# A change to a kernel

A Trainium2 kernel in Tile for eight cores. Each change is traced through the code before it is run; then its result is given, and at the end why.

## The inputs

From the reference program:

~~~python
D_MODEL = 1024
BATCH = 1
SEQ = 256
DEPTH = 2
GRID_W = 64
CTX_LEN = 256
NA_HEADS = 8
NA_HEAD_DIM = 64
NA_KH = 8
NA_KW = 16
NA_W = NA_HEADS * NA_HEAD_DIM
MLA_HEADS = 8
MLA_NOPE = 64
MLA_ROPE = 32
MLA_V = 64
MLA_Q_LORA = 256
MLA_KV_LORA = 128
MLA_OUT_W = MLA_HEADS * MLA_V
ROPE_THETA = 10000.0
Q_BLOCK = 128
MIX_W = NA_W + MLA_OUT_W
IN_COLS = 3 * NA_W + MLA_Q_LORA + MLA_KV_LORA + MLA_ROPE
SPLITS = [NA_W, 2 * NA_W, 3 * NA_W, 3 * NA_W + MLA_Q_LORA, 3 * NA_W + MLA_Q_LORA + MLA_KV_LORA]
POOL_WINDOWS = (2, 4, 8, 16)
POOL_GROUPS = len(POOL_WINDOWS)
POOL_GROUP = D_MODEL // POOL_GROUPS
FFN_DIM = 2816
N_EXPERTS = 8
TOP_K = 2
EXPERT_DIM = 3584
N_ATTN_LAYERS = (DEPTH + 1) // 2
N_POOL_LAYERS = DEPTH // 2
DEEPNORM_ALPHA = (2 * DEPTH) ** 0.25
DEEPNORM_BETA = (8 * DEPTH) ** -0.25
LN_EPS = 1e-5
RMS_EPS = 1e-6
kernel_name = 'hybrid_na_mla_pool_moe_trunk'
~~~

The reference program's inputs, by name, type and shape, before any split over the cores:

~~~text
x: bfloat16 [1, 256, 1024]
c: bfloat16 [1, 1024]
ctx: bfloat16 [1, 256, 1024]
c_ctx: bfloat16 [1024]
mod_w: bfloat16 [2, 1024, 6144]
mod_b: bfloat16 [2, 6144]
ln1_g: bfloat16 [2, 1024]
ln1_b: bfloat16 [2, 1024]
ln2_g: bfloat16 [2, 1024]
ln2_b: bfloat16 [2, 1024]
attn_w_in: bfloat16 [1, 1024, 1952]
na_rel_bias: bfloat16 [1, 8, 15, 31]
mla_q_norm: bfloat16 [1, 256]
mla_w_q_up: bfloat16 [1, 256, 768]
mla_kv_norm: bfloat16 [1, 128]
mla_w_kv_up: bfloat16 [1, 128, 1024]
attn_w_out: bfloat16 [1, 1024, 1024]
ffn_w_gate: bfloat16 [1, 1024, 2816]
ffn_w_up: bfloat16 [1, 1024, 2816]
ffn_w_down: bfloat16 [1, 2816, 1024]
pool_w: bfloat16 [1, 4, 256, 256]
pool_scale: bfloat16 [1, 1024]
moe_router: bfloat16 [1, 1024, 8]
moe_w_gate: bfloat16 [1, 8, 1024, 3584]
moe_w_up: bfloat16 [1, 8, 1024, 3584]
moe_w_down: bfloat16 [1, 8, 3584, 1024]
~~~

## The kernel

This version passes the check below. Parts that the changes do not touch are left out, as marked.

~~~python
import numpy as np
import ml_dtypes
import concourse.bass as bass
from concourse import mybir
F32 = mybir.dt.float32
BF = mybir.dt.bfloat16
I32 = mybir.dt.int32
U32 = mybir.dt.uint32
ACT = mybir.ActivationFunctionType
ALU = mybir.AluOpType
AX = mybir.AxisListType
ALL = ("core_a", "core_b", "hbm")
GROUPS = [list(range(8))]
ALPHA = 4 ** 0.25
BIG = -1.0e30
def input_shard_spec():
    return {
        "c": (None, ALL),
        "c_ctx": (ALL,),
        "mod_w": (None, ALL, None),
        "na_rel_bias": (None, ALL, None, None),
        "mla_w_q_up": (None, None, ALL),
# ... lines 23 to 29 left out
    }
def _tables():
    t = np.arange(256)
    inv = 1.0 / (10000.0 ** (np.arange(8, dtype=np.float32) / np.float32(8)))
# ... lines 34 to 70 left out
    return tq, tk, fold, mask, cnt
def _norm_t(nc, i, ptiles, sums, pst, sb, ident, pT):
    p = ptiles[i]
    ri = sb([128, 1])
    nc.vector.reciprocal(ri[:], sums[i][:])
    nc.vector.tensor_scalar(out=p[:], in0=p[:], scalar1=ri[:], scalar2=None, op0=ALU.mult)
    ptp = pst([128, 4, 128], BF)
    for kt in range(4):
        nc.tensor.transpose(ptp[:, kt, :], p[:, 128 * kt:128 * kt + 128], ident[:])
    dst = pT[:, i // 2, :, 128 * (i % 2):128 * (i % 2) + 128]
    if i % 2:
        nc.scalar.copy(dst, ptp[:])
    else:
        nc.vector.tensor_copy(dst, ptp[:])
def kernel(tc, ins, outs):
# ... lines 86 to 89 left out
    ident_d = nc.inline_tensor(np.eye(128).astype(bf), name="ident")
    flip_d = nc.inline_tensor(np.ascontiguousarray(np.eye(128)[::-1]).astype(bf), name="flip")
# ... lines 92 to 94 left out
    mask_d = nc.inline_tensor(np.ascontiguousarray(mask_np).astype(bf), name="namask")
# ... lines 96 to 98 left out
    io8_d = nc.inline_tensor(np.tile(np.arange(8, dtype=np.float32), (16, 1)), name="io8")
    io256_d = nc.inline_tensor(np.arange(1, 257).astype(bf).reshape(1, 256), name="io256")
    io512_d = nc.inline_tensor(np.arange(1, 513, dtype=np.float32).reshape(1, 512), name="io512")
    with (
        tc.sbuf_pool(name="const", bufs=1) as cp,
        tc.sbuf_pool(name="bw", bufs=1) as bp,
        tc.sbuf_pool(name="work", bufs=1) as kp,
        tc.sbuf_pool(name="moe", bufs=3) as ep,
        tc.tile_pool(name="psb", bufs=1, space=bass.MemoryType.PSUM) as psb,
        tc.tile_pool(name="ps", bufs=4, space=bass.MemoryType.PSUM) as ps,
    ):
        pid = nc.partition_id()
        uid = [0]
        early = tc.sbuf_pool(name="early", bufs=1)
        wp = early.__enter__()
        cur = [wp]
        def sb(shape, dt=F32, pool=None, name=None):
            uid[0] += 1
            return (pool or cur[0]).tile(shape, dt, name=name or f"t{uid[0]}")
        def pst(shape, dt=F32):
            return ps.tile(shape, dt, name="g")
        mm = nc.tensor.matmul
        def gather(send, pat, recv, alltoall=False):
            with tc.collective(replica_groups=GROUPS, shared_outs=[recv], sems=1) as cc:
                (r,) = cc.sems
                kw = {"rearrange": pat} if alltoall else {"repeat": pat}
                inc = cc.remote_dma_broadcast_einops(recv, send, remote_sem=r, **kw)
                cc.wait_inc(r, inc, acquire=[recv])
# ... lines 127 to 131 left out
        m0 = wp.tile([128, 2048], BF, name="m0")
        ld(out=m0[:, 0:1024], in_=ins["mod_w"][0, :, 0:1024])
        ld(out=m0[:, 1024:2048], in_=ins["mod_w"][0, :, 1024:2048])
        xown = wp.tile([64, 1024], BF, name="xown")
        ld(out=xown[0:32, :], in_=ins["x"][0, bass.ds(pid * 32, 32), :])
        ld(out=xown[32:64, :], in_=ins["ctx"][0, bass.ds(pid * 32, 32), :])
        ident = cp.tile([128, 128], BF, name="ident_s")
# ... lines 139 to 142 left out
        wlat = wp.tile([128, 8, 416], BF, name="wlat")
        for h in range(2):
            ld(out=wlat[:, 4 * h:4 * h + 4, :], in_=w_in[:, 4 * h:4 * h + 4, 1536:1952])
        tkt = cp.tile([64, 64], F32, name="tkt")
        ld(out=tkt[:], in_=tk_d[bass.ds(pid, 1), :, :].rearrange("a p f -> p (a f)"))
        fold = cp.tile([64, 128], F32, name="fold_s")
        ld(out=fold[:], in_=fold_d[:])
        prow2 = sb([75, 128], BF)
        ld(out=prow2[72:74, :], in_=ins["mla_q_norm"].rearrange("l (k p) -> (l k) p", p=128))
        ld(out=prow2[74:75, :], in_=ins["mla_kv_norm"][:, :])
        for i, nm in enumerate(("ln1_g", "ln1_b", "ln2_g", "ln2_b")):
# ... lines 154 to 156 left out
        wts = {}
        def then(out_, in_):
            steps.append((ld, out_, in_))
        def release(n, after=None):
            if after is not None:
                jk = sb([1, 1], after.dtype, pool=kp)
                ld(out=jk[:], in_=after)
            for _ in range(n):
                if steps:
                    f, o_, i_ = steps.pop(0)
                    f(out=o_, in_=i_)
        xtok = wp.tile([128, 4, 1024], BF, name="xtok")
# ... lines 169 to 172 left out
        wna = wp.tile([128, 8, 3, 64], BF, name="wna")
        for j in range(3):
            then(wna[:, :, j, :], w_in[:, :, bass.ds(pid * 64 + 512 * j, 64)])
        wq = wp.tile([128, 2, 128], BF, name="wq")
        then(wq[:, :, 0:96], ins["mla_w_q_up"][0].rearrange("(k p) c -> p k c", p=128))
        wkv = wp.tile([128, 128], BF, name="wkv")
        then(wkv[:], ins["mla_w_kv_up"][0])
        tq = cp.tile([128, 256], F32, name="tq_s")
        then(tq[:], tq_d[:])
        namask = cp.tile([128, 2, 256], BF, name="namask_s")
        then(namask[:], mask_d[:])
        nab = wp.tile([128, 2, 256], BF, name="nab")
# ... lines 185 to 189 left out
        flip = cp.tile([128, 128], BF, name="flip_s")
        then(flip[:], flip_d[:])
        N_E1 = len(steps)
        m1 = wp.tile([128, 4096], BF, name="m1")
        m2 = wp.tile([128, 6144], BF, name="m2")
# ... lines 195 to 198 left out
        wo = bp.tile([128, 1024], BF, name="wo")
        for j in range(2):
            then(wo[64 * j:64 * j + 64, :], ins["attn_w_out"][0, bass.ds(pid * 64 + 512 * j, 64), :])
        fg = bp.tile([128, 8, 352], BF, name="fg")
        fu = bp.tile([128, 8, 352], BF, name="fu")
# ... lines 204 to 207 left out
        cnt = cp.tile([128, 128], F32, name="cnt_s")
        then(cnt[:], cnt_d[bass.ds(pid, 1), :, :].rearrange("a p f -> p (a f)"))
        fd = bp.tile([128, 3, 1024], BF, name="fd")
# ... lines 211 to 213 left out
        pw = bp.tile([128, 4, 2, 256], BF, name="pw")
        then(pw[:], ins["pool_w"][0].rearrange("g (k p) c -> p g k c", p=128))
        rw = bp.tile([128, 8, 8], BF, name="rw")
        then(rw[:], ins["moe_router"][0].rearrange("(k p) e -> p k e", p=128))
        tri = cp.tile([128, 128], BF, name="tri_s")
        then(tri[:], tri_d[:])
        id8 = cp.tile([8, 8], F32, name="id8_s")
        then(id8[:], id8_d[:])
        io8 = cp.tile([16, 8], F32, name="io8_s")
        then(io8[:], io8_d[:])
        io256 = cp.tile([128, 256], BF, name="io256_s")
        then(io256[:], io256_d[:].to_broadcast([128, 256]))
        io512 = cp.tile([128, 512], F32, name="io512_s")
        then(io512[:], io512_d[:].to_broadcast([128, 512]))
        lnr = cp.tile([128, 2, 128], BF, name="lnr")
        for i, nm in enumerate(("ln2_g", "ln2_b")):
            then(lnr[:, i, :], ins[nm][1:2, bass.ds(pid * 128, 128)].to_broadcast([128, 128]))
        grow, brow = lnr[:, 0, :], lnr[:, 1, :]
        N_Y = len(steps) - N_E1 - N_E2
        def load_expert(e):
            pool_e = lp if e in (3, 4) else ep
            wgu = pool_e.tile([128, 2, 8, 448], BF, name="wgu")
            wd = pool_e.tile([128, 4, 1024], BF, name="wd")
            wts[e] = (wgu, wd)
            nc.gpsimd.memset(wd[0:64, 3, :], 0.0)
            for i, nm in enumerate(("moe_w_gate", "moe_w_up")):
                src = ins[nm][0, e].rearrange("(k p) c -> p k c", p=128)
                for hf in range(2):
                    then(wgu[:, i, 4 * hf:4 * hf + 4, :], src[:, 4 * hf:4 * hf + 4, :])
            dsrc = ins["moe_w_down"][0, e]
            for t in range(3):
                then(wd[:, t, :], dsrc[128 * t:128 * t + 128, :])
            then(wd[64:128, 3, :], dsrc[384:448, :])
        ones = cp.tile([128, 128], BF, name="ones")
        nc.vector.memset(ones[:], 1.0)
        onesm = cp.tile([128, 3, 128], BF, name="onesm")
        for i, n in enumerate((1024, 256, 128)):
            nc.vector.memset(onesm[:, i, :], 1.0 / n)
        onesf = cp.tile([128, 8], F32, name="onesf")
        nc.vector.memset(onesf[:], 1.0)
        eps6 = cp.tile([128, 1], F32, name="eps6")
# ... lines 255 to 261 left out
        s4 = sb([128, 4], BF)
# ... lines 263 to 273 left out
        release(N_E1, after=e1r[0:1, 0, 0:1])
# ... lines 275 to 277 left out
        xo = kp.tile([128, 8, 64], BF, name="xo")
        nc.vector.tensor_copy(xo[:], pxo[:])
        pt1 = pst([128, 96], BF)
        nc.tensor.transpose(pt1[:], prow1[:], ident[0:96, 0:96])
        mb = sb([128, 96], pool=kp)
        nc.vector.tensor_copy(mb[:], pt1[:])
        for o in (8, 32, 56, 80):
            nc.vector.tensor_scalar(out=mb[:, o:o + 8], in0=mb[:, o:o + 8], scalar1=1.0, scalar2=None, op0=ALU.add)
        pt2 = pst([128, 76], BF)
        nc.tensor.transpose(pt2[:, 0:75], prow2[:], ident[0:75, 0:75])
        par = sb([128, 75], pool=kp)
        nc.vector.tensor_copy(par[:], pt2[:, 0:75])
        def lnp(i, l):
            return par[:, 16 * i + 8 * l:16 * i + 8 * l + 8]
        gqk = par[:, 72:75]
        wkr = wp.tile([128, 8, 64], BF, name="wkr")
        nc.gpsimd.tensor_copy(wkr[:, :, 0:32], wlat[:, :, 384:416])
        for g in range(2):
            for h in range(2):
# ... lines 297 to 300 left out
        nc.vector.tensor_tensor(md[:], md[:], mb[:, 0:16].unsqueeze(1).to_broadcast([128, 2, 16]), ALU.add)
        def bc(v, n=32):
            return v.unsqueeze(2).to_broadcast([128, 8, n])
        ho = sb([128, 8, 64])
        hhi = sb([128, 8, 64], BF)
        hlo = sb([128, 8, 64], BF)
        for s in range(2):
            sl = slice(32 * s, 32 * s + 32)
            nc.vector.tensor_tensor(ho[:, :, sl], xo[:, :, sl], bc(md[:, s, 8:16]), ALU.mult)
            nc.vector.tensor_tensor(ho[:, :, sl], ho[:, :, sl], bc(md[:, s, 0:8]), ALU.add)
            nc.scalar.copy(hhi[:, :, sl], ho[:, :, sl])
        for s in range(2):
            sl = slice(32 * s, 32 * s + 32)
            nc.vector.tensor_tensor(hlo[:, :, sl], ho[:, :, sl], hhi[:, :, sl], ALU.subtract)
        pq = pst([128, 2, 32])
        for m in range(2):
            for i, hh in enumerate((hhi, hlo)):
                for k in range(8):
                    mm(pq[:, m, :], lhsT=wlat[:, k, 128 * m:128 * m + 128], rhs=hh[:, k, 0:32],
                       start=(k == 0 and i == 0), stop=(k == 7 and i == 1))
        pkv = pst([128, 64])
        pkr = pst([64, 64])
        for i, hh in enumerate((hhi, hlo)):
            for k in range(8):
                mm(pkv[:], lhsT=wlat[:, k, 256:384], rhs=hh[:, k, :], start=(k == 0 and i == 0), stop=(k == 7 and i == 1))
        sq = sb([128, 128], BF)
        nc.scalar.activation(sq[:, 0:64], pq[:].rearrange("p a b -> p (a b)"), ACT.Square)
        nc.scalar.activation(sq[:, 64:128], pkv[:], ACT.Square)
        for i, hh in enumerate((hhi, hlo)):
            for k in range(8):
                mm(pkr[:], lhsT=wkr[:, k, :], rhs=hh[:, k, :], start=(k == 0 and i == 0), stop=(k == 7 and i == 1))
        pss = pst([128, 96])
        for m in range(2):
            mm(pss[:, 0:32], lhsT=onesm[:, 1, :], rhs=sq[:, 32 * m:32 * m + 32], start=(m == 0), stop=(m == 1))
        mm(pss[:, 32:96], lhsT=onesm[:, 2, :], rhs=sq[:, 64:128], start=True, stop=True)
        rs = sb([128, 96])
        nc.scalar.activation(rs[:], pss[:], ACT.Ln, bias=eps6[:])
        nc.scalar.activation(rs[:], rs[:], ACT.Exp, scale=-0.5)
        trk = sb([64, 64])
        nc.vector.tensor_tensor(trk[:], pkr[:], tkt[:], ALU.mult)
        lat = sb([128, 192])
        for m in range(2):
            nc.vector.scalar_tensor_tensor(lat[:, 32 * m:32 * m + 32], pq[:, m, :], gqk[:, m:m + 1], rs[:, 0:32], ALU.mult, ALU.mult)
        nc.vector.scalar_tensor_tensor(lat[:, 64:128], pkv[:], gqk[:, 2:3], rs[:, 32:96], ALU.mult, ALU.mult)
        pfold = pst([128, 64])
        mm(pfold[:], lhsT=fold[:], rhs=trk[:], start=True, stop=True)
        nc.scalar.copy(lat[:, 128:192], pfold[:])
        e2 = sb([128, 384], BF)
        nc.vector.tensor_copy(e2[:, 0:192], lat[:])
        nc.vector.tensor_tensor(e2[:, 192:384], lat[:], e2[:, 0:192], ALU.subtract)
        xT = wp.tile([128, 8, 512], BF, name="xT")
        for t in range(4):
# ... lines 353 to 359 left out
        hT = wp.tile([128, 8, 512], BF, name="hT")
        lg = sb([128, 8, 384], BF)
        gather(e2[:], "R p f -> S p R f", lg[:])
        release(N_E2, after=lg[0:1, 0, 0:1])
        for s in range(2):
            for k in range(8):
                sl = slice(256 * (1 - s), 256 * (1 - s) + 256)
                if k % 4 == 3:
                    nc.scalar.activation(hT[:, k, sl], xT[:, k, sl], ACT.Identity,
                                         scale=md[:, s, 8 + k:9 + k], bias=md[:, s, k:k + 1])
                else:
                    nc.vector.tensor_scalar(out=hT[:, k, sl], in0=xT[:, k, sl], scalar1=md[:, s, 8 + k:9 + k],
                                            scalar2=md[:, s, k:k + 1], op0=ALU.mult, op1=ALU.add)
        for g in range(2):
            for h in range(2):
                nc.vector.tensor_copy(wq[:, :, 96 + 16 * g + 8 * h:104 + 16 * g + 8 * h],
                                      wq[:, :, 64 + 16 * g + 8 * (1 - h):72 + 16 * g + 8 * (1 - h)])
        pqa = pst([64, 256])
        for k in range(8):
            mm(pqa[:], lhsT=wna[:, k, 0, :], rhs=hT[:, k, 256:512], start=(k == 0), stop=(k == 7))
        qa = sb([64, 256], BF)
        nc.scalar.mul(qa[:], pqa[:], 0.125)
        pka = pst([64, 512])
        for k in range(8):
            mm(pka[:], lhsT=wna[:, k, 1, :], rhs=hT[:, k, :], start=(k == 0), stop=(k == 7))
        ka = sb([64, 512], BF)
        nc.vector.tensor_copy(ka[:], pka[:])
        scs = psb.tile([128, 4, 512], F32, name="yps")
        for t in range(2):
            mm(scs[:, t, :], lhsT=qa[:, 128 * t:128 * t + 128], rhs=ka[:], start=True, stop=False)
            mm(scs[:, t, 256:512], lhsT=flip[:], rhs=nab[:, t, :], start=False, stop=False)
            mm(scs[:, t, 256:512], lhsT=ident[:], rhs=namask[:, t, :], start=False, stop=True)
        pqm = pst([128, 256])
        n = 0
        for k in range(2):
            for o in (0, 192):
                mm(pqm[:].rearrange("p (r t) -> p r t", r=8), lhsT=wq[:, k, :], rhs=lg[:, :, o + 32 * k:o + 32 * k + 32],
                   start=(n == 0), stop=(n == 3))
                n += 1
        pkn = pst([64, 512])
        for i, o in enumerate((64, 256)):
            mm(pkn[:].rearrange("p (r t) -> p r t", r=8), lhsT=wkv[:, 0:64], rhs=lg[:, :, o:o + 64], start=(i == 0), stop=(i == 1))
        qf = sb([128, 256])
        nc.vector.tensor_tensor(qf[:], pqm[:], tq[:], ALU.mult)
        qhi = sb([128, 256], BF)
        nc.vector.tensor_copy(qhi[:], qf[:])
        qlo = sb([128, 256], BF)
        nc.vector.tensor_tensor(qlo[:], qf[:], qhi[:], ALU.subtract)
        khi = sb([128, 512], BF)
        klo = sb([128, 512], BF)
        nc.gpsimd.tensor_copy(khi[64:128, :].rearrange("p (r t) -> p r t", r=8), lg[64:128, :, 128:192])
        nc.gpsimd.tensor_copy(klo[64:128, :].rearrange("p (r t) -> p r t", r=8), lg[64:128, :, 320:384])
        nc.scalar.copy(khi[0:64, :], pkn[:])
        nc.vector.tensor_tensor(klo[0:64, :], pkn[:], khi[0:64, :], ALU.subtract)
        pva = pst([128, 4, 64])
        for t in range(4):
            for k in range(8):
                mm(pva[:, t, :], lhsT=hT[:, k, 128 * t:128 * t + 128], rhs=wna[:, k, 2, :], start=(k == 0), stop=(k == 7))
        for t in range(2):
            sl = slice(128 * t, 128 * t + 128)
            mm(scs[:, 2 + t, :], lhsT=qhi[:, sl], rhs=khi[:], start=True, stop=False)
            mm(scs[:, 2 + t, :], lhsT=qlo[:, sl], rhs=khi[:], start=False, stop=False)
            mm(scs[:, 2 + t, :], lhsT=qhi[:, sl], rhs=klo[:], start=False, stop=True)
        pvb = pst([128, 4, 64])
        for t in range(8):
            b = 64 * (t % 2)
            mm(pvb[b:b + 64, t // 2, :], lhsT=lg[:, t, 64:128], rhs=wkv[:, 64:128], start=True, stop=True)
        pr = pst([128, 80, 4])
        for b in range(80):
            wsrc = m1[:, 128 * b:128 * b + 128] if b < 32 else m2[:, 128 * (b - 32):128 * (b - 32) + 128]
            mm(pr[:, b, :], lhsT=wsrc, rhs=s4[:], start=True, stop=True)
        pT = sb([128, 2, 4, 256], BF)
        va = sb([128, 4, 64], BF)
        vb = sb([128, 4, 64], BF)
        ptiles, sums = [], []
        for i in range(4):
            nm = sb([128, 1])
            nc.vector.tensor_reduce(nm[:], scs[:, i, :], AX.X, ALU.max, negate=True)
            p = sb([128, 512], BF)
            ssum = sb([128, 1])
            nc.scalar.activation(p[:], scs[:, i, :], ACT.Exp, bias=nm[:], accum_out=ssum[:])
            if i == 0:
                nc.scalar.copy(va[:], pva[:])
            if i == 1:
                nc.scalar.copy(vb[:], pvb[:])
            ptiles.append(p)
            sums.append(ssum)
            if i:
                _norm_t(nc, i - 1, ptiles, sums, pst, sb, ident, pT)
        _norm_t(nc, 3, ptiles, sums, pst, sb, ident, pT)
        po = pst([128, 256])
        for h, v in enumerate((va, vb)):
            for kt in range(4):
                mm(po[64 * h:64 * h + 64, :], lhsT=v[:, kt, :], rhs=pT[:, h, kt, :], start=(kt == 0), stop=(kt == 3))
        oT = sb([128, 256], BF, pool=kp)
        nc.vector.tensor_copy(oT[:], po[:])
        prS = sb([128, 80])
        nc.scalar.copy(prS[:], pr[:, :, 2])
        e1b = sb([128, 80])
        nc.vector.tensor_tensor(e1b[:], pr[:, :, 0], prS[:], ALU.add)
        e1br = sb([128, 8, 80])
        gather(e1b[:], "R p f -> S p R f", e1br[:])
        mv = sb([128, 80], pool=kp)
        def modv(l, ch):
            o = ch * 8 - 16 if l == 0 else 32 + ch * 8
            return mv[:, o:o + 8]
        def rs_send(yps):
            ya = [cur[0].tile([128, 8, 4, 32], BF, name=f"ysend{h}") for h in range(2)]
            yr_ = [cur[0].tile([128, 8, 128], BF, name=f"yrecv{h}") for h in range(2)]
            for h in range(2):
                src = yps[:, 4 * h:4 * h + 4, :].rearrange("p f (d t) -> p f d t", d=8)
                dst = ya[h][:].rearrange("p d f t -> p f d t")
                if h:
                    nc.scalar.copy(dst, src)
                else:
                    nc.vector.tensor_copy(dst, src)
            with tc.collective(replica_groups=GROUPS, shared_outs=[yr_[0][:], yr_[1][:]], sems=1) as cc:
                (r,) = cc.sems
                inc = 0
                for h in range(2):
                    inc += cc.remote_dma_broadcast_einops(yr_[h][:], ya[h][:].rearrange("p d f t -> p d (f t)"), remote_sem=r,
                                                          rearrange="R P S F -> S P R F")
                cc.wait_inc(r, inc, acquire=[yr_[0][:], yr_[1][:]])
            return yr_
        def rs_sum(yr_):
            py = pst([128, 8, 32])
            for h in range(2):
                for r in range(8):
                    mm(py[:, 4 * h:4 * h + 4, :].rearrange("p f t -> p (f t)"), lhsT=ident[:], rhs=yr_[h][:, r, :], start=(r == 0), stop=(r == 7))
            return py
        def fuse(gain, beta, sc, sh):
            gb = sb([128, 2, 8], pool=kp)
            nc.gpsimd.tensor_tensor(gb[:, 0, :], gain, sc, ALU.mult)
            nc.gpsimd.tensor_tensor(gb[:, 1, :], beta, sc, ALU.mult)
            nc.gpsimd.tensor_tensor(gb[:, 1, :], gb[:, 1, :], sh, ALU.add)
            return gb
        def layernorm(xa, py, gv, gain, beta, gb, dst):
            r = sb([128, 8, 32], name="ln_r")
            nc.vector.tensor_tensor(r[:], py[:], bc(gv), ALU.mult)
            nc.vector.tensor_tensor(r[:], r[:], xa, ALU.add)
            r2 = sb([128, 8, 2, 32], BF, name="ln_r2")
            nc.scalar.activation(r2[:, :, 1, :], r[:], ACT.Square)
            nc.vector.tensor_copy(r2[:, :, 0, :], r[:])
            pstat = pst([128, 2, 32])
            for k in range(8):
                mm(pstat[:], lhsT=onesm[:, 0, :], rhs=r2[:, k, :, :], start=(k == 0), stop=(k == 7))
            st = sb([128, 32], name="ln_st")
            nc.scalar.activation(st[:], pstat[:, 0, :], ACT.Square)
            var = sb([128, 32], name="ln_var")
            nc.vector.scalar_tensor_tensor(var[:], pstat[:, 1, :], 1e-5, st[:], ALU.add, ALU.subtract)
            nc.scalar.activation(var[:], var[:], ACT.Ln)
            nc.scalar.activation(var[:], var[:], ACT.Exp, scale=-0.5)
            mean = pstat[:, 0, :].unsqueeze(1).to_broadcast([128, 8, 32])
            rstd = var[:].unsqueeze(1).to_broadcast([128, 8, 32])
            rg = sb([128, 8, 32], name="ln_rg")
            nc.vector.tensor_tensor(r[:], r[:], mean, ALU.subtract)
            nc.vector.tensor_tensor(rg[:], r[:], bc(gb[:, 0, :]), ALU.mult)
            nc.vector.tensor_tensor(rg[:], rg[:], rstd, ALU.mult)
            nc.vector.tensor_tensor(dst, rg[:], bc(gb[:, 1, :]), ALU.add)
            xn = sb([128, 8, 32], pool=kp)
            nc.gpsimd.tensor_tensor(xn[:], r[:], rstd, ALU.mult)
            nc.gpsimd.tensor_tensor(xn[:], xn[:], bc(gain), ALU.mult)
            nc.gpsimd.tensor_tensor(xn[:], xn[:], bc(beta), ALU.add)
            nc.gpsimd.tensor_scalar(out=xn[:], in0=xn[:], scalar1=ALPHA, scalar2=None, op0=ALU.mult)
            return xn
        yps = psb.tile([128, 8, 256], F32, name="yps")
        for f in range(8):
            mm(yps[:, f, :], lhsT=wo[:, 128 * f:128 * f + 128], rhs=oT[:], start=True, stop=True)
        xa0 = sb([128, 8, 32], pool=kp)
        nc.gpsimd.tensor_scalar(out=xa0[:], in0=xo[:, :, 0:32], scalar1=ALPHA, scalar2=None, op0=ALU.mult)
        nc.vector.tensor_reduce(mv[:], e1br[:].rearrange("p r f -> p f r"), AX.X, ALU.add)
        nc.vector.tensor_tensor(mv[:], mv[:], mb[:, 16:96], ALU.add)
        early.__exit__(None, None, None)
        late = tc.sbuf_pool(name="late", bufs=2, reuse_waits="tile")
        lp = late.__enter__()
        mid = tc.sbuf_pool(name="mid", bufs=1, reuse_waits="tile")
        cur[0] = mid.__enter__()
        yr0 = rs_send(yps)
        for e in range(3):
            load_expert(e)
        release(N_Y + 2, after=yr0[0][0:1, 0, 0:1])
        gb0 = fuse(lnp(0, 0), lnp(1, 0), modv(0, 4), modv(0, 3))
        gb1 = fuse(lnp(2, 0), lnp(3, 0), modv(1, 1), modv(1, 0))
        gb2 = fuse(lnp(0, 1), lnp(1, 1), modv(1, 4), modv(1, 3))
        gps = sb([128, 8], pool=kp)
        nc.gpsimd.tensor_tensor(gps[:], modv(1, 2), par[:, 64:72], ALU.mult)
        g2o = kp.tile([128, 1], F32, name="g2o")
        nc.gpsimd.tensor_copy(g2o[:], modv(1, 5)[:, bass.ds(pid, 1)])
        h1 = sb([128, 8, 32], BF)
        xa1 = layernorm(xa0[:], rs_sum(yr0), modv(0, 2), lnp(0, 0), lnp(1, 0), gb0, h1[:])
        nc.scalar.preload_act_table_set("silu_and_others")
        h1g = sb([128, 8, 256], BF)
        gather(h1[:].rearrange("p f t -> p (f t)"), "R p f -> S p R f", h1g[:])
        release(9, after=h1g[0:1, 0, 0:1])
        hv = h1g[:].rearrange("p r (f t) -> p f r t", f=8)
        hid = sb([128, 3, 256], BF)
        for c in range(3):
            rows = 128 if c < 2 else 96
            pgu = pst([128, 2, 256])
            for i, w in enumerate((fg, fu)):
                for k in range(8):
                    mm(pgu[0:rows, i, :].rearrange("p (r t) -> p r t", r=8), lhsT=w[:, k, 128 * c:128 * c + rows], rhs=hv[:, k, :, :],
# ... lines 562 to 566 left out
        yps = psb.tile([128, 8, 256], F32, name="yps")
        for f in range(8):
            for c in range(3):
                rows = 128 if c < 2 else 96
                mm(yps[:, f, :], lhsT=fd[0:rows, c, 128 * f:128 * f + 128], rhs=hid[0:rows, c, :], start=(c == 0), stop=(c == 2))
        yr1 = rs_send(yps)
        release(5, after=yr1[0][0:1, 0, 0:1])
        hx = sb([128, 8, 48])
        xa2 = layernorm(xa1[:], rs_sum(yr1), modv(0, 5), lnp(2, 0), lnp(3, 0), gb1, hx[:, :, 8:40])
        e6 = sb([128, 8, 16], BF)
        nc.scalar.copy(e6[:, :, 0:8], hx[:, :, 8:16])
        nc.vector.tensor_copy(e6[:, :, 8:16], hx[:, :, 32:40])
        hal = sb([128, 10, 128], BF)
        nc.vector.memset(hal[:, 0, :], 0.0)
        nc.vector.memset(hal[:, 9, :], 0.0)
        gather(e6[:].rearrange("p f t -> p (f t)"), "R p f -> S p R f", hal[:, 1:9, :])
        release(4, after=hal[0:1, 1, 0:1])
        hal4 = hal[:].rearrange("p s (f t) -> p s f t", f=8)
        nc.vector.tensor_copy(hx[:, :, 0:8], hal4[:, bass.ds(pid, 1), :, 8:16].rearrange("p a f t -> p (a f) t"))
        nc.scalar.copy(hx[:, :, 40:48], hal4[:, bass.ds(pid + 2, 1), :, 0:8].rearrange("p a f t -> p (a f) t"))
        sw = [sb([128, 8, 48]) for _ in range(4)]
        nc.vector.tensor_tensor(sw[0][:, :, 0:47], hx[:, :, 0:47], hx[:, :, 1:48], ALU.add)
        nc.vector.tensor_tensor(sw[1][:, 2:8, 0:45], sw[0][:, 2:8, 0:45], sw[0][:, 2:8, 2:47], ALU.add)
        nc.vector.tensor_tensor(sw[2][:, 4:8, 0:41], sw[1][:, 4:8, 0:41], sw[1][:, 4:8, 4:45], ALU.add)
# ... lines 591 to 596 left out
        nc.vector.tensor_tensor(mix[:], av[:], hx[:, :, 8:40], ALU.subtract)
        py = pst([128, 8, 32])
        for g in range(4):
            for o in range(2):
                for k in range(2):
                    mm(py[:, 2 * g + o, :], lhsT=pw[:, g, k, 128 * o:128 * o + 128], rhs=mix[:, 2 * g + k, :], start=(k == 0), stop=(k == 1))
        h2 = sb([128, 8, 32])
        ax2 = layernorm(xa2[:], py, gps[:], lnp(0, 1), lnp(1, 1), gb2, h2[:])
        h2h = sb([128, 8, 32], BF, pool=kp)
        nc.scalar.copy(h2h[:], h2[:])
        h2l = sb([128, 8, 32], BF, pool=kp)
        nc.vector.tensor_tensor(h2l[:], h2[:], h2h[:], ALU.subtract)
        for e in (3, 4):
            load_expert(e)
# ... lines 611 to 648 left out
        for i in range(2):
            nc.vector.tensor_tensor(eq[:, i, :, :], io8[:].unsqueeze(1).to_broadcast([16, 2, 8]),
                                    tif[:, :, i:i + 1].to_broadcast([16, 2, 8]), ALU.is_equal)
        nc.vector.tensor_scalar(out=w12[:, :, 0:1], in0=w12[:, :, 1:2], scalar1=1.0, scalar2=None, op0=ALU.add)
        nc.vector.reciprocal(w12[:, :, 0:1], w12[:, :, 0:1])
        nc.vector.tensor_tensor(w12[:, :, 1:2], w12[:, :, 1:2], w12[:, :, 0:1], ALU.mult)
        gts = sb([16, 2, 8])
        for i in range(2):
            nc.vector.tensor_tensor(eq[:, i, :, :], eq[:, i, :, :], w12[:, :, i:i + 1].to_broadcast([16, 2, 8]), ALU.mult)
        nc.vector.tensor_tensor(gts[:], eq[:, 0, :, :], eq[:, 1, :, :], ALU.add)
        h2t = mp.tile([128, 2, 1024], BF, name="h2t", bufs=1)
        gal = mp.tile([128, 2, 8], F32, name="gal", bufs=1)
        ax2r = mp.tile([128, 8, 32], F32, name="ax2r", bufs=1)
        with tc.collective(replica_groups=GROUPS, shared_outs=[h2t[:], gal[:], ax2r[:]], sems=3) as cc:
            r0, r1, r2 = cc.sems
            i0 = cc.remote_dma_broadcast_einops(h2t[:], h2s[:], remote_sem=r0, repeat="R p j f -> S (R p) j f")
            i1 = cc.remote_dma_broadcast_einops(gal[:], gts[:], remote_sem=r1, repeat="R p j e -> S (R p) j e")
            cc.wait_inc(r0, i0, acquire=[h2t[:]])
            cc.wait_inc(r1, i1, acquire=[gal[:]])
            i2 = cc.remote_dma_broadcast_einops(ax2r[:], ax2[:], remote_sem=r2, rearrange="R p S t -> S p R t")
            cc.wait_inc(r2, i2, acquire=[ax2r[:]])
        release(100, after=h2t[0:1, 0, 0:1])
        msk = sb([128, 16], BF)
        nc.vector.tensor_scalar(out=msk[:], in0=gal[:].rearrange("p j e -> p (j e)"), scalar1=0.0, scalar2=None, op0=ALU.is_gt)
        prk = pst([128, 24])
        mm(prk[:, 16:24], lhsT=ones[:], rhs=msk[:, 0:8], start=True, stop=False)
        mm(prk[:, 16:24], lhsT=ones[:], rhs=msk[:, 8:16], start=False, stop=True)
        mm(prk[:, 0:8], lhsT=tri[:], rhs=msk[:, 0:8], start=True, stop=True)
# ... lines 677 to 694 left out
        yps = psb.tile([128, 8, 256], F32, name="yps")
# ... lines 696 to 698 left out
        ysl = mp.tile([128, 8, 768], BF, name="ysl", bufs=1)
        hse = [mp.tile([128, 8, 256], BF, name=f"hse{b}", bufs=1) for b in range(2)]
        hid2 = [mp.tile([128, 4, 256], BF, name=f"hid2{b}", bufs=1) for b in range(2)]
        sel = [mp.tile([128, 2, 256], BF, name=f"sel{b}", bufs=1) for b in range(2)]
        sil = [mp.tile([128, 256], BF, name=f"sil{b}", bufs=1) for b in range(2)]
        for b in range(2):
            nc.gpsimd.memset(hid2[b][0:64, 3, :], 0.0)
        ET = mybir.EngineType
        why = "counts of 256 tokens"
        def rload(ap, eng, lo, hi):
            return nc.values_load(ap, engines=[eng], min_val=lo, max_val=hi, skip_runtime_bounds_check_because=why)
        def gather_e(e):
            n_pe = rload(cnti[0:1, e:e + 1], ET.PE, 1, 256)
            n_act = rload(cnti[0:1, e:e + 1], ET.Activation, 1, 256)
            spe = nc.tensor.shape_register(e)
            nc.tensor.move_shape([spe], [[(1, n_pe)]])
            sac = nc.scalar.shape_register(e)
            nc.scalar.move_shape([sac], [[(1, n_act), (256, 2)]])
            st = sel[e % 2]
            for j in range(2):
                nc.vector.tensor_scalar(out=st[:, j, :], in0=io256[:], scalar1=rks[:, 8 * j + e:8 * j + e + 1], scalar2=None, op0=ALU.is_equal)
            for b in range(4):
                for f in range(2):
                    for j in range(2):
                        mm(pgu[b][:, f, :].shape_from_register(spe), lhsT=h2t[:, j, 256 * b + 128 * f:256 * b + 128 * f + 128],
                           rhs=st[:, j, :].shape_from_register(spe), start=(j == 0), stop=(j == 1))
                nc.scalar.activation(hse[e % 2][:, 2 * b:2 * b + 2, :].shape_from_register(sac), pgu[b][:].shape_from_register(sac), ACT.Copy)
            return spe
        def gate_up(e, spe):
            for c in range(4):
                lo, c0 = (0, 128 * c) if c < 3 else (64, 320)
                for i in range(2):
                    for k in range(8):
                        mm(pgu[c][:, i, :].shape_from_register(spe), lhsT=wts[e][0][:, i, k, c0:c0 + 128],
                           rhs=hse[e % 2][:, k, :].shape_from_register(spe), start=(k == 0), stop=(k == 7))
                s = sil[c % 2]
                nc.scalar.activation(s[lo:128, :], pgu[c][lo:128, 0, :], ACT.Silu)
                nc.vector.tensor_tensor(hid2[e % 2][lo:128, c, :], s[lo:128, :], pgu[c][lo:128, 1, :], ALU.mult)
        def down(e, spe):
            for f in range(8):
                for c in range(4):
                    mm(yps[:, f, :].shape_from_register(spe), lhsT=wts[e][1][:, c, 128 * f:128 * f + 128],
                       rhs=hid2[e % 2][:, c, :].shape_from_register(spe), start=(c == 0), stop=(c == 3))
            if e == 0:
                o_d = o_a = 0
            else:
                o_d = rload(offi[0:1, e:e + 1], ET.DVE, 0, 512)
                o_a = rload(offi[0:1, e:e + 1], ET.Activation, 0, 512)
            nc.vector.tensor_copy(ysl[:, 0:4, bass.ds(o_d, 256)], yps[:, 0:4, :])
            nc.scalar.copy(ysl[:, 4:8, bass.ds(o_a, 256)], yps[:, 4:8, :])
        sp = {0: gather_e(0)}
        for e in range(8):
            gate_up(e, sp[e])
            if e + 1 < 8:
                sp[e + 1] = gather_e(e + 1)
            down(e, sp[e])
            if e == 0:
                pr2 = sb([128, 2, 4])
                nc.vector.tensor_reduce(pr2[:, :, 0:1], pos[:], AX.X, ALU.max)
                nc.vector.tensor_reduce(pr2[:, :, 1:2], pos[:], AX.X, ALU.add)
                nc.vector.tensor_tensor(pr2[:, :, 1:2], pr2[:, :, 1:2], pr2[:, :, 0:1], ALU.subtract)
                gq = sb([128, 2, 8])
# ... lines 761 to 765 left out
                gsl = mp.tile([128, 2, 512], BF, name="gsl", bufs=1)
                gs2 = mp.tile([128, 2, 512], BF, name="gs2", bufs=1)
# ... lines 768 to 778 left out
        gm = mp.tile([128, 4, 256], BF, name="gm", bufs=1)
# ... lines 780 to 786 left out
        yT = mp.tile([128, 4, 128], BF, name="yT", bufs=1)
# ... lines 788 to 819 left out
        rstd = sb([128, 2])
# ... lines 821 to 828 left out
        xr = mp.tile([128, 2, 8, 128], BF, name="xr", bufs=1)
# ... lines 830 to 834 left out
~~~

## The check

Each version is built for the chip and then run in the instruction-level simulator with its race detector on. The run must end, and the outputs must be finite and agree with the reference within bounds. A version can fail by a data race, a semaphore race, a deadlock, NaN or inf, wrong values, a read of memory that it has not written, or a refusal by the build. The simulator fills memory that was never written with NaN and refuses most reads of bytes that still belong to an earlier tile. Tile gives a tile its slot at its first write; tiles of one tag take their slots in the order in which the code first writes them, while other ready work may be reordered; a deadlock over slots is found when the kernel is built.

## Change 1, to the kernel above

~~~diff
--- before.py
+++ after.py
@@ -106,6 +106,7 @@
         tc.sbuf_pool(name="moe", bufs=3) as ep,
         tc.tile_pool(name="psb", bufs=1, space=bass.MemoryType.PSUM) as psb,
         tc.tile_pool(name="ps", bufs=4, space=bass.MemoryType.PSUM) as ps,
+        tc.manual_schedule(engines={mybir.EngineType.SP, mybir.EngineType.Activation, mybir.EngineType.DVE, mybir.EngineType.PE}),
     ):
         pid = nc.partition_id()
         uid = [0]
@@ -281,12 +282,9 @@
         nc.tensor.transpose(pt1[:], prow1[:], ident[0:96, 0:96])
         mb = sb([128, 96], pool=kp)
         nc.vector.tensor_copy(mb[:], pt1[:])
-        for o in (8, 32, 56, 80):
-            nc.vector.tensor_scalar(out=mb[:, o:o + 8], in0=mb[:, o:o + 8], scalar1=1.0, scalar2=None, op0=ALU.add)
-        pt2 = pst([128, 76], BF)
-        nc.tensor.transpose(pt2[:, 0:75], prow2[:], ident[0:75, 0:75])
+        mb3 = mb[:].rearrange("p (c k) -> p c k", k=8)[:, 1::3, :]
+        nc.vector.tensor_scalar(out=mb3, in0=mb3, scalar1=1.0, scalar2=None, op0=ALU.add)
         par = sb([128, 75], pool=kp)
-        nc.vector.tensor_copy(par[:], pt2[:, 0:75])
         def lnp(i, l):
             return par[:, 16 * i + 8 * l:16 * i + 8 * l + 8]
         gqk = par[:, 72:75]
@@ -312,23 +310,25 @@
         for s in range(2):
             sl = slice(32 * s, 32 * s + 32)
             nc.vector.tensor_tensor(hlo[:, :, sl], ho[:, :, sl], hhi[:, :, sl], ALU.subtract)
-        pq = pst([128, 2, 32])
-        for m in range(2):
-            for i, hh in enumerate((hhi, hlo)):
+        plat = psb.tile([128, 4, 512], F32, name="yps")
+        pq = plat[:, 0:2, 0:32]
+        pkv = plat[:, 2, 0:64]
+        pkr = plat[0:64, 3, 0:64]
+        pt2 = pst([128, 76], BF)
+        nc.tensor.transpose(pt2[:, 0:75], prow2[:], ident[0:75, 0:75])
+        nc.vector.tensor_copy(par[:], pt2[:, 0:75])
+        for i, hh in enumerate((hhi, hlo)):
+            for m in range(2):
                 for k in range(8):
                     mm(pq[:, m, :], lhsT=wlat[:, k, 128 * m:128 * m + 128], rhs=hh[:, k, 0:32],
                        start=(k == 0 and i == 0), stop=(k == 7 and i == 1))
-        pkv = pst([128, 64])
-        pkr = pst([64, 64])
-        for i, hh in enumerate((hhi, hlo)):
             for k in range(8):
-                mm(pkv[:], lhsT=wlat[:, k, 256:384], rhs=hh[:, k, :], start=(k == 0 and i == 0), stop=(k == 7 and i == 1))
+                mm(pkv, lhsT=wlat[:, k, 256:384], rhs=hh[:, k, :], start=(k == 0 and i == 0), stop=(k == 7 and i == 1))
+            for k in range(8):
+                mm(pkr, lhsT=wkr[:, k, :], rhs=hh[:, k, :], start=(k == 0 and i == 0), stop=(k == 7 and i == 1))
         sq = sb([128, 128], BF)
-        nc.scalar.activation(sq[:, 0:64], pq[:].rearrange("p a b -> p (a b)"), ACT.Square)
-        nc.scalar.activation(sq[:, 64:128], pkv[:], ACT.Square)
-        for i, hh in enumerate((hhi, hlo)):
-            for k in range(8):
-                mm(pkr[:], lhsT=wkr[:, k, :], rhs=hh[:, k, :], start=(k == 0 and i == 0), stop=(k == 7 and i == 1))
+        nc.scalar.activation(sq[:, 0:64].rearrange("p (m t) -> p m t", m=2), pq, ACT.Square)
+        nc.scalar.activation(sq[:, 64:128], pkv, ACT.Square)
         pss = pst([128, 96])
         for m in range(2):
             mm(pss[:, 0:32], lhsT=onesm[:, 1, :], rhs=sq[:, 32 * m:32 * m + 32], start=(m == 0), stop=(m == 1))
@@ -337,14 +337,14 @@
         nc.scalar.activation(rs[:], pss[:], ACT.Ln, bias=eps6[:])
         nc.scalar.activation(rs[:], rs[:], ACT.Exp, scale=-0.5)
         trk = sb([64, 64])
-        nc.vector.tensor_tensor(trk[:], pkr[:], tkt[:], ALU.mult)
+        nc.vector.tensor_tensor(trk[:], pkr, tkt[:], ALU.mult)
         lat = sb([128, 192])
-        for m in range(2):
-            nc.vector.scalar_tensor_tensor(lat[:, 32 * m:32 * m + 32], pq[:, m, :], gqk[:, m:m + 1], rs[:, 0:32], ALU.mult, ALU.mult)
-        nc.vector.scalar_tensor_tensor(lat[:, 64:128], pkv[:], gqk[:, 2:3], rs[:, 32:96], ALU.mult, ALU.mult)
         pfold = pst([128, 64])
         mm(pfold[:], lhsT=fold[:], rhs=trk[:], start=True, stop=True)
         nc.scalar.copy(lat[:, 128:192], pfold[:])
+        for m in range(2):
+            nc.vector.scalar_tensor_tensor(lat[:, 32 * m:32 * m + 32], pq[:, m, :], gqk[:, m:m + 1], rs[:, 0:32], ALU.mult, ALU.mult)
+        nc.vector.scalar_tensor_tensor(lat[:, 64:128], pkv, gqk[:, 2:3], rs[:, 32:96], ALU.mult, ALU.mult)
         e2 = sb([128, 384], BF)
         nc.vector.tensor_copy(e2[:, 0:192], lat[:])
         nc.vector.tensor_tensor(e2[:, 192:384], lat[:], e2[:, 0:192], ALU.subtract)
@@ -372,23 +372,18 @@
                                             scalar2=md[:, s, k:k + 1], op0=ALU.mult, op1=ALU.add)
         for g in range(2):
             for h in range(2):
-                nc.vector.tensor_copy(wq[:, :, 96 + 16 * g + 8 * h:104 + 16 * g + 8 * h],
+                nc.gpsimd.tensor_copy(wq[:, :, 96 + 16 * g + 8 * h:104 + 16 * g + 8 * h],
                                       wq[:, :, 64 + 16 * g + 8 * (1 - h):72 + 16 * g + 8 * (1 - h)])
         pqa = pst([64, 256])
         for k in range(8):
             mm(pqa[:], lhsT=wna[:, k, 0, :], rhs=hT[:, k, 256:512], start=(k == 0), stop=(k == 7))
-        qa = sb([64, 256], BF)
-        nc.scalar.mul(qa[:], pqa[:], 0.125)
         pka = pst([64, 512])
         for k in range(8):
             mm(pka[:], lhsT=wna[:, k, 1, :], rhs=hT[:, k, :], start=(k == 0), stop=(k == 7))
+        qa = sb([64, 256], BF)
+        nc.scalar.mul(qa[:], pqa[:], 0.125)
         ka = sb([64, 512], BF)
         nc.vector.tensor_copy(ka[:], pka[:])
-        scs = psb.tile([128, 4, 512], F32, name="yps")
-        for t in range(2):
-            mm(scs[:, t, :], lhsT=qa[:, 128 * t:128 * t + 128], rhs=ka[:], start=True, stop=False)
-            mm(scs[:, t, 256:512], lhsT=flip[:], rhs=nab[:, t, :], start=False, stop=False)
-            mm(scs[:, t, 256:512], lhsT=ident[:], rhs=namask[:, t, :], start=False, stop=True)
         pqm = pst([128, 256])
         n = 0
         for k in range(2):
@@ -399,18 +394,23 @@
         pkn = pst([64, 512])
         for i, o in enumerate((64, 256)):
             mm(pkn[:].rearrange("p (r t) -> p r t", r=8), lhsT=wkv[:, 0:64], rhs=lg[:, :, o:o + 64], start=(i == 0), stop=(i == 1))
+        khi = sb([128, 512], BF)
+        klo = sb([128, 512], BF)
+        nc.gpsimd.tensor_copy(khi[64:128, :].rearrange("p (r t) -> p r t", r=8), lg[64:128, :, 128:192])
+        nc.gpsimd.tensor_copy(klo[64:128, :].rearrange("p (r t) -> p r t", r=8), lg[64:128, :, 320:384])
+        nc.scalar.copy(khi[0:64, :], pkn[:])
         qf = sb([128, 256])
         nc.vector.tensor_tensor(qf[:], pqm[:], tq[:], ALU.mult)
         qhi = sb([128, 256], BF)
         nc.vector.tensor_copy(qhi[:], qf[:])
         qlo = sb([128, 256], BF)
         nc.vector.tensor_tensor(qlo[:], qf[:], qhi[:], ALU.subtract)
-        khi = sb([128, 512], BF)
-        klo = sb([128, 512], BF)
-        nc.gpsimd.tensor_copy(khi[64:128, :].rearrange("p (r t) -> p r t", r=8), lg[64:128, :, 128:192])
-        nc.gpsimd.tensor_copy(klo[64:128, :].rearrange("p (r t) -> p r t", r=8), lg[64:128, :, 320:384])
-        nc.scalar.copy(khi[0:64, :], pkn[:])
         nc.vector.tensor_tensor(klo[0:64, :], pkn[:], khi[0:64, :], ALU.subtract)
+        scs = psb.tile([128, 4, 512], F32, name="yps")
+        for t in range(2):
+            mm(scs[:, t, :], lhsT=qa[:, 128 * t:128 * t + 128], rhs=ka[:], start=True, stop=False)
+            mm(scs[:, t, 256:512], lhsT=flip[:], rhs=nab[:, t, :], start=False, stop=False)
+            mm(scs[:, t, 256:512], lhsT=ident[:], rhs=namask[:, t, :], start=False, stop=True)
         pva = pst([128, 4, 64])
         for t in range(4):
             for k in range(8):
@@ -424,40 +424,68 @@
         for t in range(8):
             b = 64 * (t % 2)
             mm(pvb[b:b + 64, t // 2, :], lhsT=lg[:, t, 64:128], rhs=wkv[:, 64:128], start=True, stop=True)
-        pr = pst([128, 80, 4])
-        for b in range(80):
-            wsrc = m1[:, 128 * b:128 * b + 128] if b < 32 else m2[:, 128 * (b - 32):128 * (b - 32) + 128]
-            mm(pr[:, b, :], lhsT=wsrc, rhs=s4[:], start=True, stop=True)
         pT = sb([128, 2, 4, 256], BF)
         va = sb([128, 4, 64], BF)
         vb = sb([128, 4, 64], BF)
-        ptiles, sums = [], []
-        for i in range(4):
-            nm = sb([128, 1])
-            nc.vector.tensor_reduce(nm[:], scs[:, i, :], AX.X, ALU.max, negate=True)
-            p = sb([128, 512], BF)
-            ssum = sb([128, 1])
-            nc.scalar.activation(p[:], scs[:, i, :], ACT.Exp, bias=nm[:], accum_out=ssum[:])
-            if i == 0:
-                nc.scalar.copy(va[:], pva[:])
-            if i == 1:
-                nc.scalar.copy(vb[:], pvb[:])
-            ptiles.append(p)
-            sums.append(ssum)
-            if i:
-                _norm_t(nc, i - 1, ptiles, sums, pst, sb, ident, pT)
-        _norm_t(nc, 3, ptiles, sums, pst, sb, ident, pT)
+        pb = [sb([128, 512], BF) for _ in range(4)]
+        nmx = [sb([128, 1]) for _ in range(4)]
+        ssum = [sb([128, 1]) for _ in range(4)]
         po = pst([128, 256])
-        for h, v in enumerate((va, vb)):
+        oT = sb([128, 256], BF, pool=kp)
+        def s_max(i):
+            nc.vector.tensor_reduce(nmx[i][:], scs[:, i, :], AX.X, ALU.max, negate=True)
+        def s_exp(i):
+            nc.scalar.activation(pb[i][:], scs[:, i, :], ACT.Exp, bias=nmx[i][:], accum_out=ssum[i][:])
+        def s_norm(i):
+            nc.vector.reciprocal(ssum[i][:], ssum[i][:])
+            nc.vector.tensor_scalar(out=pb[i][:], in0=pb[i][:], scalar1=ssum[i][:], scalar2=None, op0=ALU.mult)
+        def s_trans(i, eng):
+            ptp = pst([128, 4, 128], BF)
             for kt in range(4):
-                mm(po[64 * h:64 * h + 64, :], lhsT=v[:, kt, :], rhs=pT[:, h, kt, :], start=(kt == 0), stop=(kt == 3))
-        oT = sb([128, 256], BF, pool=kp)
-        nc.vector.tensor_copy(oT[:], po[:])
+                nc.tensor.transpose(ptp[:, kt, :], pb[i][:, 128 * kt:128 * kt + 128], ident[:])
+            dst = pT[:, i // 2, :, 128 * (i % 2):128 * (i % 2) + 128]
+            if eng == "act":
+                nc.scalar.copy(dst, ptp[:])
+            else:
+                nc.vector.tensor_copy(dst, ptp[:])
+        def s_pv(h):
+            v = (va, vb)[h]
+            sl = slice(64 * h, 64 * h + 64)
+            for kt in range(4):
+                mm(po[sl, :], lhsT=v[:, kt, :], rhs=pT[:, h, kt, :], start=(kt == 0), stop=(kt == 3))
+        s_max(0)
+        s_exp(0)
+        s_max(1)
+        s_exp(1)
+        nc.scalar.copy(va[:], pva[:])
+        s_norm(0)
+        s_max(2)
+        s_trans(0, "dve")
+        s_norm(1)
+        s_exp(2)
+        nc.scalar.copy(vb[:], pvb[:])
+        s_max(3)
+        s_trans(1, "act")
+        s_exp(3)
+        s_norm(2)
+        s_trans(2, "dve")
+        s_norm(3)
+        s_pv(0)
+        pr = pst([128, 80, 4])
+        for b in range(40):
+            wsrc = m1[:, 128 * b:128 * b + 128] if b < 32 else m2[:, 128 * (b - 32):128 * (b - 32) + 128]
+            mm(pr[:, b, :], lhsT=wsrc, rhs=s4[:], start=True, stop=True)
+        s_trans(3, "act")
+        nc.vector.tensor_copy(oT[0:64, :], po[0:64, :])
+        for b in range(40, 80):
+            mm(pr[:, b, :], lhsT=m2[:, 128 * (b - 32):128 * (b - 32) + 128], rhs=s4[:], start=True, stop=True)
+        s_pv(1)
+        nc.vector.tensor_copy(oT[64:128, :], po[64:128, :])
         prS = sb([128, 80])
         nc.scalar.copy(prS[:], pr[:, :, 2])
         e1b = sb([128, 80])
         nc.vector.tensor_tensor(e1b[:], pr[:, :, 0], prS[:], ALU.add)
-        e1br = sb([128, 8, 80])
+        e1br = sb([128, 8, 80], pool=kp)
         gather(e1b[:], "R p f -> S p R f", e1br[:])
         mv = sb([128, 80], pool=kp)
         def modv(l, ch):
@@ -517,24 +545,25 @@
             nc.vector.tensor_tensor(rg[:], rg[:], rstd, ALU.mult)
             nc.vector.tensor_tensor(dst, rg[:], bc(gb[:, 1, :]), ALU.add)
             xn = sb([128, 8, 32], pool=kp)
-            nc.gpsimd.tensor_tensor(xn[:], r[:], rstd, ALU.mult)
-            nc.gpsimd.tensor_tensor(xn[:], xn[:], bc(gain), ALU.mult)
-            nc.gpsimd.tensor_tensor(xn[:], xn[:], bc(beta), ALU.add)
-            nc.gpsimd.tensor_scalar(out=xn[:], in0=xn[:], scalar1=ALPHA, scalar2=None, op0=ALU.mult)
-            return xn
+            def rest():
+                nc.gpsimd.tensor_tensor(xn[:], r[:], rstd, ALU.mult)
+                nc.gpsimd.tensor_tensor(xn[:], xn[:], bc(gain), ALU.mult)
+                nc.gpsimd.tensor_tensor(xn[:], xn[:], bc(beta), ALU.add)
+                nc.gpsimd.tensor_scalar(out=xn[:], in0=xn[:], scalar1=ALPHA, scalar2=None, op0=ALU.mult)
+            return xn, rest
         yps = psb.tile([128, 8, 256], F32, name="yps")
         for f in range(8):
             mm(yps[:, f, :], lhsT=wo[:, 128 * f:128 * f + 128], rhs=oT[:], start=True, stop=True)
         xa0 = sb([128, 8, 32], pool=kp)
         nc.gpsimd.tensor_scalar(out=xa0[:], in0=xo[:, :, 0:32], scalar1=ALPHA, scalar2=None, op0=ALU.mult)
-        nc.vector.tensor_reduce(mv[:], e1br[:].rearrange("p r f -> p f r"), AX.X, ALU.add)
-        nc.vector.tensor_tensor(mv[:], mv[:], mb[:, 16:96], ALU.add)
         early.__exit__(None, None, None)
         late = tc.sbuf_pool(name="late", bufs=2, reuse_waits="tile")
         lp = late.__enter__()
         mid = tc.sbuf_pool(name="mid", bufs=1, reuse_waits="tile")
         cur[0] = mid.__enter__()
         yr0 = rs_send(yps)
+        nc.vector.tensor_reduce(mv[:], e1br[:].rearrange("p r f -> p f r"), AX.X, ALU.add)
+        nc.vector.tensor_tensor(mv[:], mv[:], mb[:, 16:96], ALU.add)
         for e in range(3):
             load_expert(e)
         release(N_Y + 2, after=yr0[0][0:1, 0, 0:1])
@@ -546,10 +575,11 @@
         g2o = kp.tile([128, 1], F32, name="g2o")
         nc.gpsimd.tensor_copy(g2o[:], modv(1, 5)[:, bass.ds(pid, 1)])
         h1 = sb([128, 8, 32], BF)
-        xa1 = layernorm(xa0[:], rs_sum(yr0), modv(0, 2), lnp(0, 0), lnp(1, 0), gb0, h1[:])
+        xa1, rest1 = layernorm(xa0[:], rs_sum(yr0), modv(0, 2), lnp(0, 0), lnp(1, 0), gb0, h1[:])
         nc.scalar.preload_act_table_set("silu_and_others")
         h1g = sb([128, 8, 256], BF)
         gather(h1[:].rearrange("p f t -> p (f t)"), "R p f -> S p R f", h1g[:])
+        rest1()
         release(9, after=h1g[0:1, 0, 0:1])
         hv = h1g[:].rearrange("p r (f t) -> p f r t", f=8)
         hid = sb([128, 3, 256], BF)
@@ -572,7 +602,7 @@
         yr1 = rs_send(yps)
         release(5, after=yr1[0][0:1, 0, 0:1])
         hx = sb([128, 8, 48])
-        xa2 = layernorm(xa1[:], rs_sum(yr1), modv(0, 5), lnp(2, 0), lnp(3, 0), gb1, hx[:, :, 8:40])
+        xa2, rest2 = layernorm(xa1[:], rs_sum(yr1), modv(0, 5), lnp(2, 0), lnp(3, 0), gb1, hx[:, :, 8:40])
         e6 = sb([128, 8, 16], BF)
         nc.scalar.copy(e6[:, :, 0:8], hx[:, :, 8:16])
         nc.vector.tensor_copy(e6[:, :, 8:16], hx[:, :, 32:40])
@@ -580,6 +610,7 @@
         nc.vector.memset(hal[:, 0, :], 0.0)
         nc.vector.memset(hal[:, 9, :], 0.0)
         gather(e6[:].rearrange("p f t -> p (f t)"), "R p f -> S p R f", hal[:, 1:9, :])
+        rest2()
         release(4, after=hal[0:1, 1, 0:1])
         hal4 = hal[:].rearrange("p s (f t) -> p s f t", f=8)
         nc.vector.tensor_copy(hx[:, :, 0:8], hal4[:, bass.ds(pid, 1), :, 8:16].rearrange("p a f t -> p (a f) t"))
@@ -601,7 +632,7 @@
                 for k in range(2):
                     mm(py[:, 2 * g + o, :], lhsT=pw[:, g, k, 128 * o:128 * o + 128], rhs=mix[:, 2 * g + k, :], start=(k == 0), stop=(k == 1))
         h2 = sb([128, 8, 32])
-        ax2 = layernorm(xa2[:], py, gps[:], lnp(0, 1), lnp(1, 1), gb2, h2[:])
+        ax2, rest3 = layernorm(xa2[:], py, gps[:], lnp(0, 1), lnp(1, 1), gb2, h2[:])
         h2h = sb([128, 8, 32], BF, pool=kp)
         nc.scalar.copy(h2h[:], h2[:])
         h2l = sb([128, 8, 32], BF, pool=kp)
@@ -652,6 +683,7 @@
         nc.vector.tensor_scalar(out=w12[:, :, 0:1], in0=w12[:, :, 1:2], scalar1=1.0, scalar2=None, op0=ALU.add)
         nc.vector.reciprocal(w12[:, :, 0:1], w12[:, :, 0:1])
         nc.vector.tensor_tensor(w12[:, :, 1:2], w12[:, :, 1:2], w12[:, :, 0:1], ALU.mult)
+        nc.scalar.preload_act_table_set("silu_and_others")
         gts = sb([16, 2, 8])
         for i in range(2):
             nc.vector.tensor_tensor(eq[:, i, :, :], eq[:, i, :, :], w12[:, :, i:i + 1].to_broadcast([16, 2, 8]), ALU.mult)
@@ -665,6 +697,7 @@
             i1 = cc.remote_dma_broadcast_einops(gal[:], gts[:], remote_sem=r1, repeat="R p j e -> S (R p) j e")
             cc.wait_inc(r0, i0, acquire=[h2t[:]])
             cc.wait_inc(r1, i1, acquire=[gal[:]])
+            rest3()
             i2 = cc.remote_dma_broadcast_einops(ax2r[:], ax2[:], remote_sem=r2, rearrange="R p S t -> S p R t")
             cc.wait_inc(r2, i2, acquire=[ax2r[:]])
         release(100, after=h2t[0:1, 0, 0:1])
@@ -734,11 +767,12 @@
                 s = sil[c % 2]
                 nc.scalar.activation(s[lo:128, :], pgu[c][lo:128, 0, :], ACT.Silu)
                 nc.vector.tensor_tensor(hid2[e % 2][lo:128, c, :], s[lo:128, :], pgu[c][lo:128, 1, :], ALU.mult)
-        def down(e, spe):
+        def down(e, spe, part):
             for f in range(8):
-                for c in range(4):
+                for c in ((0, 1, 2), (3,))[part]:
                     mm(yps[:, f, :].shape_from_register(spe), lhsT=wts[e][1][:, c, 128 * f:128 * f + 128],
-                       rhs=hid2[e % 2][:, c, :].shape_from_register(spe), start=(c == 0), stop=(c == 3))
+                       rhs=hid2[e % 2][:, c, :].shape_from_register(spe), start=(c == 0 and f % 2 == 0), stop=(c == 3), skip_group_check=True)
+        def y_out(e):
             if e == 0:
                 o_d = o_a = 0
             else:
@@ -749,9 +783,13 @@
         sp = {0: gather_e(0)}
         for e in range(8):
             gate_up(e, sp[e])
+            if e == 7:
+                nc.scalar.preload_act_table_set("natural_log_exp_and_others")
+            down(e, sp[e], 0)
             if e + 1 < 8:
                 sp[e + 1] = gather_e(e + 1)
-            down(e, sp[e])
+            down(e, sp[e], 1)
+            y_out(e)
             if e == 0:
                 pr2 = sb([128, 2, 4])
                 nc.vector.tensor_reduce(pr2[:, :, 0:1], pos[:], AX.X, ALU.max)
~~~

### Trace

1. Hunks, in order.
   - `tc.manual_schedule(engines={SP, Activation, DVE, PE})`: those four queues are taken to keep code order.
   - `mb3`: four adds become one strided add.
   - `par`: its allocation stays; `pt2` and the copy move down.
   - `plat` takes tag `yps`; `pq`, `pkv`, `pkr` become views of its four banks, and their matmuls are regrouped.
   - `sq`, `trk`, `lat` read the views; the `lat` products follow `pfold`.
   - The `wq` copies move to Pool; `qa`, `khi`/`klo` and `scs` are reordered.
   - Softmax is staged by hand; `pr` is split 40/40; `e1br` moves to `kp`.
   - `layernorm` returns `rest`, called later three times; the `mv` reduce follows `rs_send`.
   - Two table preloads are added.
   - `down` is split into parts 0 and 1, with `y_out` separate.

2. `mb3`: 96 columns are 12 groups of 8. `1::3` gives groups 1, 4, 7, 10, hence columns 8, 32, 56, 80, the same four blocks. In-place and same shape.

3. Is `par` read before its write? `lnp` and `gqk` only form views. The first printed read is `gqk[:, m:m + 1]` in `lat`; `nc.vector.tensor_copy(par[:], pt2[:, 0:75])` comes earlier on DVE. Closed.

4. `plat` is 4 × 512 × 4 = 8192 bytes, four banks. `pq[:, 0]` and `pq[:, 1]` are in banks 0 and 1, `pkv` in 2, `pkr` in 3. The loop runs the hi half for all four groups, then the lo half, so four accumulation groups are open together. The Trainium skill (PSUM) says a starting matmul clears written bits over its whole bank in the quadrants written. Each group has its own bank, so none clears another's. `plat[0:64, 3, 0:64]` matches `wkr`'s 64 columns. The ACT square reads [128, 2, 32] and writes an equally shaped view of 64 columns. Legal.

5. Can code order jam `lat`? ACT: squares, Ln, Exp, `pfold` copy. DVE: `trk`, then `lat` products. PE: `pss`, then `pfold`. `pfold` needs only `trk`, which needs only `pkr`; Exp needs only `pss`. No loop. `scs` needs the `yps` slot; `plat`'s last reader is the `pkv` product, before `e2`, long before. The slot frees.

6. `wq` on Pool: reads lie in columns 64–95, writes in 96–127; SBUF only and no overlap. `pqm` reads `wq` afterwards through a tracked tile.

7. Slots of tag `g`, four, from `pqa`. First writes in code order: `pqa`, `pka`, `pqm`, `pkn`, `pva`, `pvb`, `ptp0`, `ptp1`, `ptp2`, `po`, `pr`, `ptp3`. `po` has its `tile()` call early but is first written in `s_pv(0)`. `pva` comes after `pqa` is read by `qa`; `pvb` after `pka` is read by `ka`; `ptp0` after `qf`; `ptp1` after `khi` and `klo`. All are earlier on ACT and DVE. `ptp2` comes after the `va` copy, `po` after the `vb` copy, `pr` after the DVE copy of `ptp0`, `ptp3` after the ACT copy of `ptp1`.

8. Do the staged queues wait in a ring?
   - ACT: exp0, exp1, `va`, exp2, `vb`, copy1, exp3, copy3.
   - DVE: max0, max1, norm0, max2, copy0, norm1, max3, norm2, copy2, norm3, low `oT`, high `oT`.
   - PE: trans0, trans1, trans2, pv0, 40 of `pr`, trans3, 40 of `pr`, pv1.
   - exp3 waits for copy1 on its queue; copy1 waits for trans1, hence norm1, hence copy0, hence trans0, hence norm0. norm3 follows exp3, and trans3 follows norm3. max3 sits before norm2 and needs only `scs`. Every wait points back.

9. `po`: pv0 writes partitions 0–63 and DVE reads them; pv1 writes 64–127, other quadrants, so its start does not touch the low half. `pr`: block 39 reads `m2` columns 896–1023; block 40 starts at 1024. Each block is complete in one matmul. The second half shares the bank, and data is not cleared by a start.

10. `e1br`: 8 × 80 × 4 = 2560 bytes per partition, moved to a pool that lives on. The reduce now follows `early.__exit__`, and `e1br` in `kp` outlives that. DVE reaches the reduce after its `ysend0` copy, and neither needs the other. The SBUF total cannot be formed from the printed lines.

11. `rest`: does a later layernorm overwrite `r` or `var` first? Both use fixed names in `cur[0]`, single buffered in `mid`. `rest1()` comes before the second `layernorm`, `rest2()` before the third. `xa2` gets its bytes from `rest2` before the third layernorm reads them; `xa1` likewise. `rest3()` fills `ax2` before `i2` sends it. All operands are SBUF (`rstd` is `var`, not `pstat`), so Pool may read them.

12. `rest3` runs at the MoE collective. Is `mid` still open there? `mp` and any exit of `mid` lie in lines 611–648, which are left out; `h2h` and `h2l` are put in `kp`, which hints at something ending soon. If `mid` is closed, `r` and `var` would be read late. This stays undecided and counts only as risk.

13. SP in code order: `release` issues a `jk` load behind each gather, then weight loads. The printed release counts do not change, nor does any printed load move. Expert loads 5–7 are in left-out lines, so their slot waits cannot be traced.

14. `down`: `yps[:, f, :]` is 1024 bytes, two f per bank. Part 0, f=0, c=0 starts and clears the bank; c=1, 2 add. f=1, c=0 has no start, finds its bits clear and overwrites; c=1, 2 add. f=6 and f=7 behave likewise in bank 3. Part 1 adds c=3 to both halves, whose bits remain set. In between, `gather_e(e+1)` writes `pgu`, whose allocation is left out; it uses shape register e+1, while part 1 keeps `spe` of e. The same n columns are used in both parts.

15. Does e=1 part 0 overwrite e=0's sums? `y_out(0)` reads `yps` earlier in code, and the tracked tile makes PE wait. ACT order is Silu of e, `hse` of e+1, then `y_out`; PE gives part 1 after `gather_e(e+1)`, so ACT's copy waits backwards only. At e=7 no gather follows and part 1 comes at once. `hid2` rows 0–63 of c=3 are zeroed in advance, as are the `wd` rows.

16. Preloads: the log set comes after the last printed Silu, leaving copies. The Trainium skill (ScalarE) says a compiler pass puts a load before each activation that needs one, so an early preload does not change values.

17. Weighing: no certain fault appears on the printed lines. The riskiest new access is the part 1 accumulation of `down`, closed by `start=(c == 0 and f % 2 == 0)`. What remains is `rest3` reading `ln_r` and `ln_var` where the pool's end is not visible. The forecast is that the version passes.

Verdict before the run: it passes the check (chance of passing: 66 in 100).

### Result

The version passed the check.

## Why change 1 passed

A near version deadlocked:

~~~text
concourse.bass_interp.DeadlockException: Deadlock detected!
Tile wd_1447 (needed by I-1448, InstMemset from kernel.py::239) is waiting for a slot of tag 'wd' (without tag= or offset=, a tile's tag is its name) of pool 'moe' (bufs=3); all of that tag's slots are held by wd_741, wd_744, wd_747.
If the tiles on a line above must be live at the same time, raise bufs= for their tag or give some of them another tag.
Core 0, ins I-720, BassTilePoolBoundary (release boundary of pool early) from kernel.py::559 deadlocked waiting for instruction I-738, InstTensorReduce from kernel.py::565 to complete in instruction I-720
[cut]
~~~

From that version to this one:

~~~diff
--- before.py
+++ after.py
@@ -486,5 +486,5 @@
         e1b = sb([128, 80])
         nc.vector.tensor_tensor(e1b[:], pr[:, :, 0], prS[:], ALU.add)
-        e1br = sb([128, 8, 80])
+        e1br = sb([128, 8, 80], pool=kp)
         gather(e1b[:], "R p f -> S p R f", e1br[:])
         mv = sb([128, 80], pool=kp)
~~~

The place that could most easily have broken is the reduce into `mv`, which this change moves below `early.__exit__(None, None, None)` and below `yr0 = rs_send(yps)`. DVE is now listed in `manual_schedule`, so the reduce stays behind the `ysend0` copy.

In the near version, `e1br = sb([128, 8, 80])` came from `early`, because `cur[0]` was still that pool. The message says that I-720, `BassTilePoolBoundary (release boundary of pool early)`, waited for I-738, an `InstTensorReduce`. That is the reduce that reads `e1br`. The other half of the ring is likely this: `ysend0` belongs to `mid`, entered after `early` closes, so its first write waits for the boundary. That write precedes the reduce on DVE. The message, which is cut, does not name the copy. The `wd_1447` line is likely a consequence, since the three experts holding the slots never get used.

The line that keeps this version right is `e1br = sb([128, 8, 80], pool=kp)`: the boundary of `early` no longer has that reader. The deciding rule, from the message and the code, is that a pool's release boundary waits for every reader of its tiles, even one written after the exit. Before the change, `early` held `e1br` safely because the reduce stood above the exit.

The trace in hindsight. The forecast was right. Step 10 decided it: it saw that the reduce now follows `early.__exit__` and that `e1br` is in `kp`. It also saw that the `ysend0` copy stands in front of the reduce on DVE. For the pool it gave lifetime as the reason, and it did not state that with `e1br` in `early` the boundary would wait for the reduce, so that the copy and the reduce would need each other. Step 17 put the greatest risk in `down` instead.

No step that the forecast rests on proves false. Step 13 is inexact in saying that `release` stands behind each gather: the printed lines have none directly behind the gather into `e1br`, and others follow `rs_send` and the `h2t` collective. Step 12 rested on left-out lines for the end of `mid`, and step 13 on left-out lines for `ld` and the loads of experts 5 to 7. The pass settles both doubts for the simulator, and the space sum that step 10 left open; a run on a chip was not run.

To carry over. When a read is moved past the exit of its tile's pool and the engines keep code order, check whether an instruction ahead of that read on its queue needs the space that the exit frees.
